# A change to a kernel

A Trainium2 kernel in Tile. Each change is traced through the code before it is run; then its result is given, and at the end why.

## The inputs

From the reference program:

~~~python
D_MODEL = 1024
BATCH = 1
SEQ = 1024
DEPTH = 1
GRID_W = 64
N_HEADS = 8
HEAD_DIM = 64
ATTN_WIDTH = N_HEADS * HEAD_DIM
CONV_WIDTH = D_MODEL // 2
CONV_K = 3
WIN_ROWS_MAX = 8
WIN_COLS = 16
Q_COL_BLOCK = 16
KEY_COL_SPAN = 32
D_FF = 4 * D_MODEL
EPS = 1e-6
NEG_INF = -1e30
PROJ_SPLITS = [ATTN_WIDTH, ATTN_WIDTH, ATTN_WIDTH, CONV_WIDTH, CONV_WIDTH, CONV_WIDTH, D_MODEL]
PROJ_WIDTH = 3 * ATTN_WIDTH + 3 * CONV_WIDTH + 2 * D_MODEL
kernel_name = "hybrid_natten2d_shortconv_gated_encoder"
_drawn_inputs = setup_inputs
def setup_inputs(seed: int = 0) -> dict:
    key = jax.random.key(seed)
    ks = jax.random.split(key, 16)
    f32 = jnp.float32
    def nrm(k, shape, scale):
        return jax.random.normal(k, shape, f32) * scale
    return {
        "x": nrm(ks[0], (BATCH, SEQ, D_MODEL), 1.0),
        "norm1_g": 1.0 + nrm(ks[1], (DEPTH, D_MODEL), 0.02),
        "w_in": nrm(ks[2], (DEPTH, D_MODEL, PROJ_WIDTH), D_MODEL ** -0.5),
        "q_norm_g": 1.0 + nrm(ks[3], (DEPTH, HEAD_DIM), 0.02),
        "k_norm_g": 1.0 + nrm(ks[4], (DEPTH, HEAD_DIM), 0.02),
        "rpb": nrm(ks[5], (DEPTH, N_HEADS, 2 * WIN_ROWS_MAX - 1, 2 * WIN_COLS - 1), 0.5),
        "conv_w": nrm(ks[6], (DEPTH, CONV_K, CONV_WIDTH), CONV_K ** -0.5),
        "w_attn_branch": nrm(ks[7], (DEPTH, ATTN_WIDTH, D_MODEL), ATTN_WIDTH ** -0.5),
        "w_conv_branch": nrm(ks[8], (DEPTH, CONV_WIDTH, D_MODEL), CONV_WIDTH ** -0.5),
        "w_o": nrm(ks[9], (DEPTH, D_MODEL, D_MODEL), D_MODEL ** -0.5),
        "norm2_g": 1.0 + nrm(ks[10], (DEPTH, D_MODEL), 0.02),
        "w_mlp_in": nrm(ks[11], (DEPTH, D_MODEL, D_FF), D_MODEL ** -0.5),
        "w_mlp_out": nrm(ks[12], (DEPTH, D_FF, D_MODEL), D_FF ** -0.5),
    }
def setup_inputs(seed=0):
    import zlib
    import numpy as np
    out = dict(_drawn_inputs(seed))
    spreads = {}
    factors = {'norm1_g': 2.842, 'q_norm_g': 22.906, 'k_norm_g': 28.354, 'norm2_g': 12.19, 'rpb': 34.065}
    for name, (base, spread) in spreads.items():
        noise = np.random.default_rng([zlib.crc32(name.encode()), seed]).standard_normal(out[name].shape)
        drawn = base * np.exp(spread * noise) if base else spread * noise
        out[name] = __import__('jax').numpy.asarray(drawn.astype(out[name].dtype))
    for name, factor in factors.items():
        out[name] = (out[name] * factor).astype(out[name].dtype)
    return out
~~~

## The kernel

This version passes the check below. Parts that the changes do not touch are left out, as marked.

~~~python
from contextlib import ExitStack
from itertools import islice
import numpy as np
import concourse.bass as bass
import concourse.tile as tile
from concourse import mybir
from concourse._compat import with_exitstack
F32 = mybir.dt.float32
F16 = mybir.dt.float16
BF16 = mybir.dt.bfloat16
I32 = mybir.dt.int32
AF = mybir.ActivationFunctionType
OP = mybir.AluOpType
# ... lines 14 to 22 left out
def plan():
# ... lines 24 to 29 left out
    for n in range(8):
        p.append((("S" if n else "G", n), block("w_in", [(3072 + 128 * n, 128), (4096 + 128 * n, 128)], 4)))
        if n % 2 == 0:
            p += branch(n // 2)
    p += [(("O", j), block("w_o", [(512 * j, 512)])) for j in range(2)]
    for q in range(16):
        p.append((("1", q), block("w_1", [(128 * q, 128), (2048 + 128 * q, 128)], 4)))
    for s in range(4):
        p.append((("2", s), [("w_2", 4 * s + k, 2, [(c, 512)]) for c in (0, 512) for k in (0, 2)]))
        p.append((("X", s), [("w_2", 16 + 4 * s + k, 2, [(c, 512)]) for c in (0, 512) for k in (0, 2)]))
    return p
@with_exitstack
def encoder_block(ctx: ExitStack, tc: tile.TileContext, x, weights, cols, gqk, rel, masks, out):
    nc = tc.nc
    V, A, G, T, SP = nc.vector, nc.scalar, nc.gpsimd, nc.tensor, nc.sync
    base = ctx.enter_context(tc.tile_pool(name="base", bufs=1))
    rawp = ctx.enter_context(tc.tile_pool(name="rawp", bufs=5))
    wsp = ctx.enter_context(tc.tile_pool(name="wsp", bufs=2))
    dram = ctx.enter_context(tc.tile_pool(name="dram", bufs=1, space=bass.MemoryType.DRAM))
    psum = ctx.enter_context(tc.tile_pool(name="psum", bufs=2, space=bass.MemoryType.PSUM))
# ... lines 50 to 52 left out
        return psum.tile([128, 512], F32, name="ps_" + tag, tag=tag, bufs=banks[tag])
    def bank16(tag):
        return psum.tile([128, 1024], F16, name="ps16_" + tag, tag=tag, bufs=banks[tag])
# ... lines 56 to 65 left out
            assert kind != "keep"
            a[1] = a[0]
        a[1] += n
        return slice(a[1] - n, a[1])
    def keep(n=1):
        return cols_of("keep", n)
    def tmp(n=1):
        return cols_of("tmp", n)
    def at(c, i, n=1):
        return slice(c.start + i, c.start + i + n)
    def mul(a, b, out=None):
        out = out or tmp(a.stop - a.start)
        V.tensor_tensor(sc[:, out], sc[:, a], sc[:, b], op=OP.mult)
        return out
    def pow2(mx, top, s, inv, floor=True, more=0):
        if floor:
            V.tensor_scalar(sc[:, mx], sc[:, mx], 1e-30, None, op0=OP.max)
            yield
        V.tensor_scalar(sci[:, inv], sci[:, mx], EXP, None, op0=OP.bitwise_and)
        yield
        V.tensor_scalar(sci[:, s], sci[:, inv], -1.0, float((254 + top) << 23), op0=OP.mult, op1=OP.add)
        V.tensor_scalar(sci[:, inv], sci[:, inv], 1.0, float(-(top + more) * (1 << 23)), op0=OP.mult, op1=OP.add)
        yield
    fg, bg = [], []
    WAIT = "w"
    def advance(g):
        try:
            return next(g) or True
        except StopIteration:
            return False
    def step(n=1):
        for _ in range(n):
            for g in list(fg):
                if not advance(g):
                    fg.remove(g)
    def tick(n=1):
        for _ in range(n):
            i = 0
            while i < len(bg):
                r = advance(bg[i])
                if not r:
                    bg.pop(i)
                elif r == WAIT and side[0]:
# ... lines 109 to 114 stand in the diff
    def flush():
        forced[0] = True
        while bg:
# ... lines 118 to 124 stand in the diff
            yield WAIT
    def built(*chs):
        forced[0] = True
        while not all(ch.split for ch in chs):
            tick()
            step()
        forced[0] = False
    ones, turn = base.tile([128, 132], BF16, name="ones"), [0]
    V.memset(ones, 1.0)
    def ones_col():
        turn[0] = (turn[0] + 1) % 4
        return ones[:, 128 + turn[0]:129 + turn[0]]
    def all_sum(a, out, bk, floor, lag=1):
        T.matmul(bk[:, 0:1], ones[:, 0:128], a, start=True, stop=True)
        yield
        yield from apart(units[0], lag)
        V.tensor_scalar(sc[:, out], bk[:, 0:1], floor, None, op0=OP.max)
        yield
    def unit(mms, post=None, steps=0, ticks=0):
        for ps, l, r, a, b in mms:
            T.matmul(ps, l, r, start=a, stop=b)
        units[0] += 1
        work[0] += len(mms) * mms[0][0].shape[-1]
        settle()
        if post:
            late.append(post)
        for i in range(max(steps, ticks)):
            if i < steps:
                step()
            if i < ticks:
                tick()
    def settle():
        while late:
            late.pop(0)()
    wpool = {"ws": wsp}
    loads, loaded, done, vhome, held, limit = [], [0], [0], [], [0], [10 ** 6]
    def load_into(t, ch, p):
        m = ch.widths[p][0] * ch.widths[p][1]
        SP.dma_start(t, bass.AP(tensor=weights.tensor, offset=weights.offset + ch.offs[p], ap=[[m, 128], [1, m]]))
    def load_upto(n):
        while loaded[0] < min(n - held[0], limit[0], len(loads)):
            ch, p = loads[loaded[0]]
            loaded[0] += 1
            t = rawp.tile([128, 1024], F32, name="raw")
            load_into(t[:, :ch.widths[p][0] * ch.widths[p][1]], ch, p)
            ch.raw.append(t)
    class Chunk:
        def __init__(self, kind, widths, tag, rows, half, more):
            self.kind, self.bank = kind, {"V": "o", "Q": "o", "K": "s", "C": "d"}.get(kind)
            self.tag, self.rows, self.widths, self.more = tag, rows, widths, more
            self.offs = []
            self.raw, self.ready, self.half = [], more > 0, half
            self.split = False
        def prep(self):
            n = len(self.widths)
            nk = sum(k for k, _ in self.widths)
            rm, a, b, s = (cols_of("prep", i) for i in (nk, 1, 1, 1))
            self.inv = keep()
            tot = sum(k * w for k, w in self.widths)
            if self.kind in "QKCG" or self.half:
                self.parts = vhome[0][:, 1] if self.half else wsp.tile([128, 2, tot], F16, name="w16_ws", tag="ws")
                for p, (k, w) in enumerate(self.widths):
                    while len(self.raw) <= p:
# ... lines 188 to 193 stand in the diff
                V.tensor_tensor(c, sc[:, a], sc[:, gm2], op=OP.mult)
                if not self.half:
                    yield from apart(units[0], 2 if self.kind == "Q" else 3)
                yield from all_sum(c, b, bank(self.bank) if self.bank else anybank(), 1e-36, not self.half)
                yield from pow2_half(b, 14, s, self.inv, more=self.more)
            else:
                yield from self.largest(rm, a, b)
                yield from pow2(b, 14, s, self.inv, False, more=self.more)
            V.tensor_scalar(sc[:, rm], sc[:, self.rows], sc[:, s], None, op0=OP.mult)
            yield
            while done[0] < self.first or self.tag not in wpool:
                yield WAIT
            if self.half is not None:
                if not self.half:
                    vhome.append(wsp.tile([128, 2, 2, tot], F16, name="w16_v", tag="ws"))
                self.parts = vhome[0][:, self.half]
            elif self.kind not in "QKCG":
                self.parts = wpool[self.tag].tile([128, 2, tot], F16, name="w16_" + self.tag, tag=self.tag)
            f = o = 0
            todo = []
            for p, (k, w) in enumerate(self.widths):
                todo.append((p, [(i * w, w, rm.start + o + i) for i in range(k)], f))
                f += k * w
                o += k
            prev = None
            for it in todo + [None]:
                if prev:
                    p, parts, f = prev
                    for o, m, c in parts:
                        hi, lo = (self.parts[:, w, f + o:f + o + m] for w in range(2))
                        V.scalar_tensor_tensor(lo, self.raw[p][:, o:o + m], sc[:, c:c + 1], hi,
# ... lines 225 to 233 stand in the diff
                prev = it
                self.split = it is None
                yield
        def largest(self, rm, a, b):
            o = 0
            for p, (k, w) in enumerate(self.widths):
                while len(self.raw) <= p:
# ... lines 241 to 246 stand in the diff
                yield WAIT
            mul(rm, self.rows, rm)
            yield
            V.tensor_reduce(sc[:, a], sc[:, rm], axis=AX, op=OP.max, apply_absolute_value=True)
            c = ones_col()
            V.tensor_copy(c, sc[:, a])
            if self.kind != "V":
                yield from apart(units[0], 3 if self.kind != "O" else 1 + (self is cO[1]))
            yield from all_sum(c, b, bank(self.bank) if self.bank else anybank(), 1e-30, self.kind != "V")
    def push(*chunks):
        for ch in chunks:
            bg.append(ch.prep())
    rowsA, rowsB, rowsM = keep(4), keep(4), keep(8)
    consts = keep(28)
    g1, g2, gm2 = at(consts, 0, 8), at(consts, 20, 8), keep()
    rows = {"A": lambda j: rowsA, "B": lambda j: rowsB, "O": lambda j: rowsM}
    chunks, offset = {}, 0
    for (kind, j), pieces in plan():
        ch = chunks[kind, j] = Chunk(kind, [(nk, sum(n for _, n in cs)) for _, _, nk, cs in pieces],
                                     {"A": "wa", "B": "wb"}.get(kind, "ws"), rows.get(kind, lambda j: g1)(j),
                                     j if kind == "V" else None, 9 if kind in "VQKCGS" else 0)
        ch.first = len(loads)
        for p, (k, w) in enumerate(ch.widths):
            ch.offs.append(offset)
            if kind != "X" and (kind, j) != ("1", 0) and (kind, j, p) != ("1", 1, 1):
                loads.append((ch, p))
            offset += 128 * k * w
    cG, cS = chunks["G", 0], {n: chunks["S", n] for n in range(1, 8)}
    cV, cConv, cA, cB, cO, c1, c2, c2x = ([chunks[k, j] for j in range(n)] for k, n in
                                              (("V", 2), ("C", 4), ("A", 4), ("B", 4), ("O", 2),
                                               ("1", 16), ("2", 4), ("X", 4)))
    cQ, cK = chunks["Q", 0], chunks["K", 0]
    cG.bank = cA[0].bank = cB[0].bank = "d"
    pqk, pln = ExitStack(), ExitStack()
    wqk = pqk.enter_context(tc.tile_pool(name="pqk", bufs=2, side="right"))
    w1p = pln.enter_context(tc.tile_pool(name="pln", bufs=2, side="right"))
    xt = base.tile([128, 8, D], F32, name="xt", tag="Q")
    u16 = base.tile([128, 4, 2, D], F16, name="u16", tag="K")
    def load_x(b):
        SP.dma_start(xt[:, b], x[b * 128:(b + 1) * 128, :])
    gq = wqk.tile([128, 2, HD], F32, name="gq", bufs=1)
    warm = tmp()
    V.memset(sc[:, warm], 1.0)
# ... lines 290 to 305 left out
    V.tensor_scalar(ident, idi, 0.0, None, op0=OP.is_equal)
    UT = base.tile([128, 2, 8, S], F16, name="uT", tag="U")
    VT = base.tile([128, 8, 2, 512], F16, name="vT", tag="V")
# ... lines 309 to 314 left out
        yield from pow2(m, top, s, inv, floor=False)
# ... lines 316 to 339 left out
    def norm(xin, sq, u, y):
        ss = tmp()
        A.activation(sq, xin, AF.Square, accum_out=sc[:, ss])
        yield
        yield from rstd(ss, D, y, 9)
        A.activation(u[:, 0], xin, AF.Copy, scale=sc[:, y])
        yield
        V.scalar_tensor_tensor(u[:, 1], xin, sc[:, y], u[:, 0], op0=OP.mult, op1=OP.subtract)
    def ln_trans(u16, b, dst):
        for s in range(2):
# ... lines 350 to 354 left out
            if s == 0:
                A.activation(o, i, AF.Copy)
# ... lines 357 to 364 left out
    def tok_mms(ps, act, b, ch, nk, w, c, n=512):
        return group(ps, [(act(sa, k)[:, b * 128:(b + 1) * 128], ch.parts[:, sw, k * w + c:k * w + c + n])
                          for k in range(nk) for sa, sw in PASSES])
    def ch_mms(ps, act, half, ch, nk, w, c):
        return group(ps, [(ch.parts[:, sw, k * w + c:k * w + c + 128], act(sa, k)[:, half * 512:half * 512 + 512])
# ... lines 370 to 378 left out
    def sforms():
        for mark, n, split in SFORM:
            yield from apart(mark, 0)
            pair = xt[:, n:n + 5:4]
            if not split:
                assert turned[0] >= n + 5
                for b in (n, n + 4):
                    A.activation(xt[:, b], xt[:, b], AF.Copy, scale=sc[:, at(ys, b)])
                z = [xt[:, b, c:c + 512] for b in (n, n + 4) for c in (0, 512)]
                for o, a, b, op in ((3, 2, 3, OP.subtract), (2, 0, 2, OP.subtract),
                                    (0, 3, 0, OP.subtract), (1, 1, 0, OP.add)):
# ... lines 390 to 394 left out
            A.activation(v4[:, :, :, 0], f, AF.Copy)
            yield
            V.tensor_tensor(v4[:, :, :, 1], f, v4[:, :, :, 0], op=OP.subtract)
            fg.append(sform_store(n, v))
    def sform_store(n, v):
        yield from apart(units[0], 1)
        A.dma_start(GS[:, n], v)
        formed[0] = n + 1
    def ln_step(b, n=1):
        for _ in range(n):
            advance(ln[b])
# ... lines 406 to 410 left out
    def v_unit(b, j, steps, ticks):
        ps = bank("ds"[b % 2])
        n, c = (512, 0) if j is None else (256, 256 * j)
        def post():
            hi, lo = (VT[:, b, s, c:c + n] for s in range(2))
            A.activation(hi, ps[:, :n], AF.Copy, scale=2.0 ** -20)
            V.scalar_tensor_tensor(lo, ps[:, :n], 2.0 ** -20, hi, op0=OP.mult, op1=OP.subtract)
# ... lines 418 to 422 left out
    tick()
    ln_step(1)
    tick(3)
    ln_step(0)
    ln_step(1)
    tick(4)
# ... lines 429 to 437 left out
    tick(2)
# ... lines 439 to 442 left out
    tick(1)
    v_unit(1, 0, 0, 0)
    tick(7)
# ... lines 446 to 448 left out
    tick(2)
    ln_step(3, 5)
    fg.append(qk_gain())
    fg.append(sforms())
    for p in range(11):
# ... lines 454 to 456 left out
        if p == 1:
            step()
            tick(2)
        elif p and p < 6:
            v_unit(p % 3, p // 3, 1, 2)
        elif p > 5:
# ... lines 463 to 484 left out
    def qk_vec(ps, inv, kind, res):
        qs = wqk.tile([128, 512], F32, name="qs", bufs=3)
        sq = wqk.tile([128, 512], F32, name="sq", bufs=1)
        A.activation(qs, ps, AF.Copy, scale=sc[:, inv])
# ... lines 489 to 505 left out
        A.activation(t[:, :, 0], q4, AF.Copy)
        yield
        V.tensor_tensor(t[:, :, 1], q4, t[:, :, 0], op=OP.subtract)
        res.append(t)
    q16 = {}
    todo = [("q", b) for b in range(8)] + [("k", b) for b in range(8)]
    def finish_qk(n):
        kind, b = todo[n]
        while not q16[n]:
            step()
        dst = QD.rearrange("p a e w t -> p (a e w) t") if kind == "q" else KD
        SP.dma_start_transpose(dst[:, :, b * 128:(b + 1) * 128], q16.pop(n)[0].rearrange("p h w r d -> p (h w r d)"))
    for n, (kind, b) in enumerate(todo):
# ... lines 519 to 523 left out
        def post(ps=ps, kind=kind, n=n, ch=ch):
            fg.append(qk_vec(ps, ch.inv, kind, q16[n]))
        unit(tok_mms(ps, actU, b, ch, 8, 512, 0), post, 4, 6 if 4 < n < 8 else 3)
        if n == 3:
            forced[0] = True
            while formed[0] < 4:
                step()
            forced[0] = False
# ... lines 532 to 537 left out
            wbias = pbias.enter_context(tc.tile_pool(name="pbias", bufs=2))
            mk = wbias.tile([128, 2, 384], BF16, name="mk", bufs=1)
            SP.dma_start(mk, masks)
            cneg, cinv = keep(), keep()
            V.tensor_scalar(sc[:, cneg], sc[:, isgq], -(2.0 ** -15), None, op0=OP.mult)
            V.tensor_scalar(sc[:, cinv], sc[:, sgq], 2.0 ** 15, None, op0=OP.mult)
            bias = {0: bias_load(0)}
        if n >= 3:
            finish_qk(n - 3)
        if n in (5, 6):
            bias_make(*bias[0], n - 5)
        if b == 7:
            flush()
    settle()
    conv_ready = {}
    def conv_start(j):
        ch = cConv[j]
        ch.cwj = cols_of("prep", 3)
        V.tensor_scalar(sc[:, ch.cwj], sc[:, at(consts, 8 + 3 * j, 3)], sc[:, ch.inv], None, op0=OP.mult)
    conv_start(0)
    push(cConv[1])
    first = [bank("o"), bank("o")]
    for half in range(2):
        unit(ch_mms(first[half], actU, half, cConv[0], 8, 384, 0), None, 8, 4)
        finish_qk(13 + half)
    while not q16[15]:
        step()
    settle()
    finish_qk(15)
    settle()
    drain()
    pqk.close()
    p2 = ExitStack()
    w2p = p2.enter_context(tc.tile_pool(name="p2", bufs=2))
    def perm(t, half=None):
        v = t.rearrange("p (r b c) -> p b r c", r=16, b=8)
        return v if half is None else v[:, 4 * half:4 * half + 4]
    def conv_post(j, g, half, ps, d):
        ch = cConv[j]
        p3 = ps.rearrange("p (b r c) -> p b r c", b=4, r=16)
        if g == 0:
            if half == 0:
                d["z"] = w2p.tile([128, S + 2], F32, name="z", bufs=1)
# ... lines 581 to 590 stand in the diff
            return
        while not d.get("taps"):
# ... lines 593 to 617 stand in the diff
        yield from pow2_half(m, 14, s, inv)
# ... lines 619 to 626 stand in the diff
            G.tensor_tensor(bl[:, b:b + 2], pv[:, b:b + 2], bh[:, b:b + 2], op=OP.subtract)
    def conv_mms(first):
        for j in range(4):
            if j:
                flush()
                conv_start(j)
            if 0 < j < 3:
                push(cConv[j + 1])
            elif j == 3:
                side[0] = True
                push(cG, cA[0], cB[0])
            d = {}
            for g in range(3):
                for half in range(2):
                    if j == 0 and g == 0:
                        ps = first[half]
                    else:
                        ps = bank("d")
                        yield from ch_mms(ps, actU, half, cConv[j], 8, 384, 128 * g)
                    conv_q.append(conv_post(j, g, half, ps, d))
    conv_q, conv_live, conv_tail = [], [], []
    for k in range(4):
# ... lines 649 to 654 stand in the diff
        while conv_live and not advance(conv_live[0]):
            conv_live.pop(0)
        for _ in range(n):
            if conv_tail and not advance(conv_tail[0]):
                conv_tail.pop(0)
    steps = [(p, i, e) for p in range(4) for i in range(8) for e in range(2)]
    N = len(steps)
    st, obank = {}, {}
    def rng(i):
        lo, hi = max(i - 1, 0), min(i + 1, 7)
        return lo, hi - lo + 1
    def at_qk(s):
        p, i, e = steps[s]
        lo, nb = rng(i)
        ps = bank("s")
        for w in range(2):
            T.matmul(ps[:, :nb * 128], QD[:, p, e, w, i * 128:(i + 1) * 128],
                     KD[:, 2 * p + e, lo * 128:(lo + nb) * 128], start=w == 0, stop=w == 1)
        st[s] = {"ps": ps, "n": nb * 128}
    def at_max(s):
        p, i, e = steps[s]
        d = st[s]
        t, m = bias[p]
        if 0 < i < 7:
            bm = m[:, e]
        else:
            bm = (t[:, e, 1:3] if i == 0 else t[:, e, 0:2]).rearrange("p b k -> p (b k)")
        z = d["z"] = w2p.tile([128, 384], F32, name="sz", bufs=5)
        d["mx"] = tmp()
        V.tensor_tensor_reduce(z[:, :d["n"]], d["ps"][:, :d["n"]], bm, sc[:, cneg], 3.0e38, OP.add, OP.min,
                               accum_out=sc[:, d["mx"]])
    def at_exp(s):
        d = st[s]
        if s % 2 == 0:
            d["sums"] = tmp(2)
        d["sm"] = at(st[s - s % 2]["sums"], s % 2)
        z = d["z"][:, :d["n"]]
        A.activation(z, z, AF.Exp, scale=-1.0, bias=sc[:, d["mx"]], accum_out=sc[:, d["sm"]])
    def at_recip(s):
        r = tmp(2)
        V.reciprocal(sc[:, r], sc[:, st[s]["sums"]])
        V.tensor_scalar(sc[:, r], sc[:, r], 2.0 ** 14, None, op0=OP.mult)
        st[s]["r"], st[s + 1]["r"] = at(r, 0), at(r, 1)
    def at_hi(s):
        d = st[s]
        n, e = d["n"], s % 2
        P = d["P"] = w2p.tile([128, 1536], F16, name="P16", bufs=3) if e == 0 else st[s - 1]["P"]
        d["hi"], d["lo"] = (P[:, (2 * e + w) * n:(2 * e + w + 1) * n] for w in range(2))
        A.activation(d["hi"], d["z"][:, :n], AF.Copy, scale=sc[:, d["r"]])
    def at_lo(s):
        d = st[s]
        V.scalar_tensor_tensor(d["lo"], d["z"][:, :d["n"]], sc[:, d["r"]], d["hi"], op0=OP.mult, op1=OP.subtract)
    def at_turn(s):
        d = st[s]
        PT = d["PT"] = w2p.tile([128, 12, 128], F16, name="PT", bufs=4)
        SP.dma_start_transpose(PT[:, :4 * d["n"] // 128], d["P"][:, :4 * d["n"]])
    def at_pv(s):
        p, i, _ = steps[s]
        lo, nb = rng(i)
        if i % 4 == 0:
            obank[p, i // 4] = bank("o")
        O = obank[p, i // 4]
        seq = [(k, sp, sv) for k in range(nb) for sp, sv in PASSES]
        for n, (k, sp, sv) in enumerate(seq):
            for e in range(2):
                hd = (2 * p + e) * HD
                T.matmul(O[64 * e:64 * e + 64, (i % 4) * 128:(i % 4 + 1) * 128],
                         VT[:, lo + k, sv, hd:hd + HD], st[s]["PT"][:, (2 * e + sp) * nb + k],
# ... lines 723 to 747 stand in the diff
        if ok(1):
            at_max(k - 1)
        if ok(4):
            at_hi(k - 4)
        if k % 2 and ok(3):
            at_recip(k - 3)
        if ok(5):
            at_lo(k - 5)
        if k % 2 == 0 and ok(6):
            at_turn(k - 6)
        if ok(1):
# ... lines 759 to 775 stand in the diff
    built(cG)
    p2.close()
    pbias.close()
    p3 = ExitStack()
    wpool["wa"] = wpool["wb"] = p3.enter_context(tc.tile_pool(name="wab", bufs=2))
    w3p = p3.enter_context(tc.tile_pool(name="p3", bufs=2))
    M = (base.tile([128, 8, S], F16, name="mH", tag="K"), base.tile([128, 8, S], F16, name="mL", tag="V"))
    actA = lambda s, k: QD[:, k, 0, s]
    actB = lambda s, k: BT[:, s, k]
    s4T = w3p.tile([128, 2, 4, 512], F16, name="s4T", bufs=1)
    free = lambda o: (lambda s: QD[:, o + s, 1].rearrange("p w t -> p (w t)").rearrange("p (k t) -> p k t", k=4))
    FORM = [lambda s: UT[:, s, 0:4, 0:512], lambda s: UT[:, s, 4:8, 0:512], lambda s: UT[:, s, 0:4, 512:1024],
            lambda s: UT[:, s, 4:8, 512:1024], free(0), free(2), lambda s: s4T[:, s]]
    actS = lambda f, s, k: FORM[f](s)[:, k]
    def turn_s(i, f):
        for n in range(4):
            for s in range(2):
                SP.dma_start_transpose(FORM[f](s)[:, :, 128 * n:128 * n + 128], GS[:, n, (3, 0, 2, 1)[i], s])
    for i, f in ((1, 4), (2, 5), (3, 6)):
        turn_s(i, f)
    def sum_of(sm):
        b, a = cols_of("prep", 1), ones_col()
        V.tensor_reduce(sc[:, b], sc[:, sm], axis=AX, op=OP.add)
        V.tensor_copy(a, sc[:, b])
        return a, work[0]
    def scale_of(am, more, n=3):
        a, mark = am
        yield from apart(mark, n * 6144, work)
        b, s, inv = cols_of("prep", 1), cols_of("prep", 1), keep()
        yield from all_sum(a, b, anybank(), 1e-36)
        yield from pow2_half(b, 14, s, inv, more)
        return s, inv
    def rows_scaled(ch, g):
        for i in range(2):
            while len(ch.raw) <= i:
                yield WAIT
            for k in range(4):
                v = ch.raw[i].rearrange("p (n k c) -> p k n c", n=2, k=4)[:, k]
                A.activation(v, v, AF.Copy, scale=sc[:, at(g, 4 * i + k)])
            yield
    def forms_sum(ch, t, gap):
        sm = cols_of("prep", 2)
        for i in range(2):
            while len(ch.raw) <= i:
                yield WAIT
# ... lines 821 to 827 left out
        ch.sum = sum_of(sm)
        yield
    def parts(todo, s, then):
        prev = None
        for n, it in enumerate(todo + [None]):
            if prev:
                o, w = prev
                V.scalar_tensor_tensor(o(1), w, sc[:, s], o(0), op0=OP.mult, op1=OP.subtract)
                then(n - 1)
            if it:
                o, w = it
                A.activation(o(0), w, AF.Copy, scale=sc[:, s])
            prev = it
            yield
    def forms_split(ch, t, s, P):
        def then(n):
            if n == 1 and ch is not c1[0]:
# ... lines 845 to 848 left out
        yield from parts([((lambda i, a=a, b=b: P[:, a:b, i]), w) for a, b, w in todo], s, then)
    def prep_s(n):
# ... lines 851 to 854 left out
        s, ch.inv = yield from scale_of(ch.sum, 9, 2)
        while done[0] < ch.first:
            yield WAIT
# ... lines 858 to 861 left out
    def seven(P, act, c0, c1, posts, steps, ticks, order=(1, 6, 5, 4, 2, 7, 3)):
        ps = {}
        at_w = P if callable(P) else lambda w, i, k: P[:, w, i, k * 128:k * 128 + 128]
        for i in order:
            f, w = SEVEN[i]
            ps[i] = anybank()[:, c0:c1]
            post = posts.get(i)
            unit(group(ps[i], [(at_w(w, sw, k), act(f, sa, k)[:, c0:c1])
                               for k in range(4) for sw, sa in PASSES]),
                 post and (lambda post=post: post(ps)), steps, ticks)
    def m_split(n, m, s):
        A.activation(M[0][:, n], m, AF.Copy, scale=sc[:, s])
        yield
        V.scalar_tensor_tensor(M[1][:, n], m, sc[:, s], M[0][:, n], op0=OP.mult, op1=OP.subtract)
# ... lines 876 to 881 left out
    def gate_units(n, tail=None):
        sg = w3p.tile([128, 4, 512], F32, name="sg")
        z = [sg[:, i] for i in range(4)]
        if n == 0:
            for g in range(2):
                for half in range(2):
                    ps = anybank()
                    unit(ch_mms(ps, actU, half, cG, 8, 256, 128 * g),
                         lambda ps=ps, g=g, half=half: A.activation(z[2 * half + g], ps, AF.Sigmoid,
                                                                    scale=sc[:, cG.inv]), 3, 4)
            return sg
        def post7(ps):
            V.tensor_tensor(z[2], ps[7], z[1], op=OP.add)
            V.tensor_tensor(z[1], ps[5], z[1], op=OP.subtract)
            V.tensor_tensor(z[3], ps[5], z[2], op=OP.subtract)
            V.tensor_tensor(z[2], ps[4], z[2], op=OP.add)
            if tail:
                A.activation(sg[:, 2:], sg[:, 2:], AF.Sigmoid, scale=sc[:, cS[n].inv])
                tail(sg, 1)
        def post3(ps):
            V.tensor_tensor(z[1], ps[3], z[1], op=OP.add)
            c = 2 if tail else 4
            A.activation(sg[:, :c], sg[:, :c], AF.Sigmoid, scale=sc[:, cS[n].inv])
            if tail:
                tail(sg, 0)
        seven(cS[n].P, actS, 0, 512, {
            1: lambda ps: A.activation(z[0], ps[1], AF.Copy),
# ... lines 909 to 920 left out
    for n in range(8):
        built(cG if n == 0 else cS[n])
        if n < 7:
            bg.append(prep_s(n + 1))
        m = w3p.tile([128, 2, 512], F32, name="m", bufs=1)
        mf = m.rearrange("p a t -> p (a t)")
        if n < 7:
# ... lines 928 to 938 left out
            late.append(lambda n=n, mf=mf: fg.append(m_done(n, mf)))
        else:
            push(cO[0])
            tick(4)
            y = w3p.tile([128, 4, 512], F32, name="gsum", bufs=1)
            branch_units(n, lambda g, half, ps, iv: A.activation(y[:, 2 * half + g], ps, AF.Copy, scale=iv))
# ... lines 945 to 957 left out
            fg.append(bound())
            def last(sg, half):
# ... lines 960 to 963 left out
                A.activation(M[0][:, 7, t], m[:, half], AF.Copy, scale=sc[:, s7])
                V.scalar_tensor_tensor(M[1][:, 7, t], m[:, half], sc[:, s7], M[0][:, 7, t],
                                       op0=OP.mult, op1=OP.subtract)
            gate_units(7, last)
            u2T = base.tile([128, 4, 2, 4, 512], F16, name="u2T", tag="U")
            c1[0].raw = [u2T[:, 3, i].rearrange("p k t -> p (k t)").bitcast(F32) for i in range(2)]
            for i in range(2):
                load_into(c1[0].raw[i], c1[0], i)
# ... lines 972 to 975 left out
            load_into(r21, c1[1], 1)
# ... lines 977 to 979 left out
    side[0] = False
# ... lines 981 to 988 left out
    def sums(f, sub):
        z = [f[:, i] for i in range(7)]
        for o, a, b, op in ((5, 0, 2, OP.subtract), (2, 2, 3, OP.subtract), (4, 2, 0, OP.subtract), (6, 1, 4, OP.add)):
# ... lines 992 to 998 left out
    def row_scale(col, n=1):
        y = tmp(n)
        for _ in rstd(at(ssq, col, n), D, y, 9):
            pass
        return y
    def normal(b, y):
        A.activation(fv[0][:, 2 * (b // 4):2 * (b // 4) + 2].rearrange("p a t -> p (a t)"), X1[:, b], AF.Copy,
                     scale=sc[:, y])
# ... lines 1007 to 1020 left out
    def high(n, part):
        for a, b, v in pieces(n, part):
            A.activation(v[:, :, 0], fv[0][:, a:b], AF.Copy)
    def low(n, part):
        for a, b, v in pieces(n, part):
            V.tensor_tensor(v[:, :, 1], fv[0][:, a:b], v[:, :, 0], op=OP.subtract)
# ... lines 1027 to 1029 left out
    def form_sums():
        for _ in sums(fv[0], V):
# ... lines 1032 to 1035 left out
    def gate(i):
        while pe_done[0] < i - 2:
            yield
    def need(i):
        while i not in ready:
            assert bg
            forced[0] = True
            tick()
            step()
        forced[0] = False
    P1 = {}
    def sums1(q):
        ch = c1[q]
# ... lines 1049 to 1052 left out
        elif q % 2 == 0:
# ... lines 1054 to 1059 left out
    def prep1(q):
        ch = c1[q]
        s, ch.inv = yield from scale_of(ch.sum, 9, 1)
# ... lines 1063 to 1071 left out
    limit[0] = c1[2].first
    def prep_m():
        ch = c1[1]
        while not ch.raw:
            yield WAIT
# ... lines 1077 to 1082 left out
        ch.sum = sum_of(sm)
        yield
        s, ch.inv = yield from scale_of(ch.sum, 9, 1)
        scaled.append(s)
    def forms_m():
        (w11, w12), (w21, w22) = ([c1[1].raw[i].rearrange("p (n m) -> p n m", n=2)[:, j] for j in range(2)]
                                  for i in range(2))
        s = scaled[0]
        three = [rawp.tile([128, 1024], F32, name="raw").bitcast(F16).rearrange("p (f i c) -> p f i c", f=2, i=2)
                 for _ in range(3)]
        spare.extend(three[:2])
        two = three[2]
        held[0], limit[0] = 3, c1[2].first + 1
# ... lines 1096 to 1106 left out
        def hi(f):
            A.activation(place(f, 0), k4(src[f]), AF.Copy, scale=sc[:, s])
        def lo(f):
            V.scalar_tensor_tensor(place(f, 1), k4(src[f]), sc[:, s], place(f, 0), op0=OP.mult, op1=OP.subtract)
        def add(o, a, b):
            V.tensor_tensor(o, a, b, op=OP.add)
        hi(0), hi(2), hi(1), lo(0), add(w11, w11, w12), lo(2)
# ... lines 1114 to 1116 left out
        add(w22, w22, w11), lo(1), hi(5), add(w21, w21, w22), hi(6)
# ... lines 1118 to 1120 left out
        hi(3), hi(4)
# ... lines 1122 to 1126 left out
        held[0], limit[0] = 1, c1[3].first
# ... lines 1128 to 1130 left out
    def proj(b, half, acts=None, mms=None):
# ... lines 1132 to 1138 left out
        else:
            mms.append((mm, fin))
    def wait(n):
        for _ in range(n):
# ... lines 1143 to 1146 left out
    bg.extend([first1(), prep_m()])
    side[0] = True
# ... lines 1149 to 1172 left out
    g1, tk = do(advance, chain), do(tick)
    tail(0, 1, do(tick, 14))
    assert 0 in ready
    tail(4, 1, sq(0), do(tick, 10))
# ... lines 1177 to 1180 left out
    tail(2, 1, do(high, 0, 1), sq(5), do(low, 0, 0), do(begin, 1), do(low, 0, 1))
    tail(6, 1, sq(2), form_sums, do(high, 1, 0))
    y = []
    tail(3, 0, sq(6), do(low, 1, 0), lambda: y.append(row_scale(4, 2)), do(high, 1, 1),
         lambda: (normal(2, at(y[0], 0)), normal(6, at(y[0], 1))), do(low, 1, 1))
    tail(7, 0, sq(3, 0), form_sums, do(high, 2, 0), do(high, 2, 1))
    tail(3, 1, sq(7, 0), do(low, 2, 0), g1, do(low, 2, 1))
    side[0] = False
    tail(7, 1, sq(3, 1), g1, lambda: normal(3, row3(3)), g1)
    fv[1] = wsp.tile([128, 7, 2, 512], F16, name="v16", tag="ws")
    def last_pair():
# ... lines 1192 to 1197 left out
        low(3, 0)
        yield from wait(3)
        bg.append(sums1(2))
        bg.extend(prep1(q) for q in range(2, 16))
        yield from wait(6)
        low(3, 1)
        limit[0] = 10 ** 6
        load_upto(done[0] + 5)
    fg.append(last_pair())
    pe_done[0] = 0
    AS, live = {}, set()
    c1w = c1
    bsum, R = [keep(4 if i else 5) for i in range(4)], [(keep(), keep()) for _ in range(4)]
    r_ready = [False] * 4
    def h_done(q, c0=0, c1=512, wait1=0, wait2=0):
        f = AS[q] if c1 < 512 else AS.pop(q)
        v = f[:, :, c0:c1]
        yield from wait(wait1)
        A.activation(v[:, 0:4], v[:, 0:4], AF.Relu)
        yield
        A.activation(v[:, 0:4], v[:, 0:4], AF.Square, scale=sc[:, c1w[q].inv],
                     accum_out=sc[:, at(bsum[q // 4], 4 if c1 < 512 else q % 4)])
        yield
        yield from wait(wait2)
        if q > 1:
            yield from sums(v, G)
        else:
            for _ in sums(v, V):
                pass
        if c1 < 512:
            return
        SP.dma_start(HS[q // 4][:, :, q % 4], f)
        live.remove(q)
        if q % 4 == 3:
            m = tmp()
            V.tensor_reduce(sc[:, m], sc[:, bsum[q // 4]], axis=AX, op=OP.max)
            yield
            yield from pow2(m, 14, *R[q // 4])
            r_ready[q // 4] = True
    def quad(q, c0=0, c1=512):
        need(q)
        if c0 == 0:
            while q - 2 in live:
                step()
            live.add(q)
            AS[q] = w4p.tile([128, 7, 512], F32, name="as", tag="as")
        ps = {}
        z = [AS[q][:, i, c0:c1] for i in range(7)]
        if q == 2:
            z[4:6] = extra
        def post6(ps):
            V.tensor_tensor(z[5], ps[6], z[4], op=OP.add)
            if c0:
                post5(ps)
        def post5(ps):
            V.tensor_tensor(z[1], ps[5], z[5], op=OP.subtract)
        def post7(ps):
            V.tensor_tensor(z[6], ps[7], z[5], op=OP.add)
            V.tensor_tensor(z[2], ps[4], z[6], op=OP.add)
            V.tensor_tensor(z[3], ps[5], z[6], op=OP.subtract)
        def post3(ps):
            V.tensor_tensor(z[1], ps[3], z[1], op=OP.add)
# ... lines 1260 to 1266 stand in the diff
            2: lambda ps: V.tensor_tensor(z[0], ps[2], z[4], op=OP.add),
            7: post7, 3: post3}, 2 if c1 == 512 else 3, 5, (1, 2, 5, 4, 6, 7, 3) if c0 else (1, 6, 5, 4, 2, 7, 3))
    def whole(q):
        quad(q)
        pe_done[0] = q + 1
    quad(0, 0, 256)
    quad(1, 0, 256)
    while pair_done[0] < 4:
        step()
    quad(0, 256, 512)
    pe_done[0] = 1
    quad(1, 256, 512)
    pe_done[0] = 2
    held[0] = 0
    for q in range(2, 14):
        whole(q)
    OPS, X2 = {}, {}
    later = {}
    def w2x_load(s):
        pool = later["pool"] if s == 1 else wsp
        X2[s] = pool.tile([128, 4, 1024], F32, name="w2x", tag="w2x" if s == 1 else "ws", bufs=1 if s == 1 else 2)
        for i in range(4):
            load_into(X2[s][:, i], c2x[s], i)
    def h_load(n):
        s, f = n // 7, ORDER[n % 7][0]
        later["h", n] = later["hf"][:, n % 4]
        SP.dma_start(later["h", n], HS[s][:, f])
    ORDER = ((0, "w11"), (4, "t2"), (1, "w21"), (5, "t3"), (2, "t1"), (3, "t4"), (6, "w22"))
    def prep2(s):
        raw, x2 = c2[s].raw, X2[s]
        w11, w12 = raw[0:2], raw[2:4]
        w21, w22 = [x2[:, i] for i in range(2)], [x2[:, i] for i in range(2, 4)]
        while not r_ready[s]:
            yield
        Rs, iR = R[s]
        sm = cols_of("prep", 6)
        if s == 0:
            yield from gate(16)
            OPS[16] = TAGS[16 % 3][0].tile([128, 2, 2, 2048], F16, name="ops", tag=TAGS[16 % 3][1])
            j = OPS[16][:, 0, 0].bitcast(BF16)
        else:
            j = later["junk"]
        for i in range(4):
            A.activation(j[:, :1024], raw[i], AF.Square, scale=sc[:, iR], accum_out=sc[:, at(sm, i)])
            yield
        for i in range(2):
            A.activation(j, x2[:, 2 * i:2 * i + 2].rearrange("p a c -> p (a c)"), AF.Square, scale=sc[:, iR],
# ... lines 1314 to 1331 left out
        for o, (f, name) in enumerate(ORDER):
# ... lines 1333 to 1339 left out
            while ("h", n) not in later:
# ... lines 1341 to 1343 left out
            hf = later.pop(("h", n)).rearrange("p k t -> p (k t)")
            A.activation(P[:, 1, 0], hf, AF.Copy, scale=sc[:, Rs])
            yield
            V.scalar_tensor_tensor(P[:, 1, 1], hf, sc[:, Rs], P[:, 1, 0], op0=OP.mult, op1=OP.subtract)
            w = {"w11": w11, "t1": w11, "t3": w12, "w21": w21, "w22": w22}.get(name) or [T2[:, i] for i in range(2)]
            for i2 in range(2):
                A.activation(P[:, 0, 0, 1024 * i2:1024 * i2 + 1024], w[i2], AF.Copy, scale=sc[:, fw])
            yield
            for i2 in range(2):
                sl = slice(1024 * i2, 1024 * i2 + 1024)
                V.scalar_tensor_tensor(P[:, 0, 1, sl], w[i2], sc[:, fw], P[:, 0, 0, sl], op0=OP.mult, op1=OP.subtract)
# ... lines 1355 to 1360 left out
            elif name == "t2":
# ... lines 1362 to 1364 left out
            elif name == "t3":
# ... lines 1366 to 1368 left out
            elif name == "t1":
                done[0] += 4
                load_upto(done[0] + 5)
                if s < 3:
                    w2x_load(s + 1)
                    bg.append(prep2(s + 1))
# ... lines 1375 to 1382 left out
    bg.append(first2())
    bg.append(prep2(0))
# ... lines 1385 to 1390 left out
    while live:
# ... lines 1392 to 1402 left out
    def combine(j, o):
# ... lines 1404 to 1407 left out
        elif o == 1:
            V.tensor_tensor(a6, a6, a1, op=OP.add)
            yield
            G.tensor_tensor(x12, x12, a6, op=OP.subtract)
        else:
            V.tensor_tensor(a7, a7, a6, op=OP.add)
            yield
            G.tensor_tensor(x22, x22, a7, op=OP.subtract)
# ... lines 1416 to 1418 left out
    for n in range(28):
        s, o = n // 7, n % 7
        need(16 + n)
        P = OPS.pop(16 + n)
        inv = c2[s].inv
        for j in range(4):
            bk = anybank()
            for c, m in ((0, 256), (256, 256)) if n == 27 and j == 3 else ((0, 512),):
                ps = bk[:, c:c + m]
                def post(ps=ps, j=j, o=o, s=s, c=c, m=m, inv=inv):
                    if o in SUM:
                        t = acc[SUM[o]][:, j]
                        if s == 0:
                            A.activation(t, ps, AF.Copy, scale=sc[:, inv])
                        else:
                            V.scalar_tensor_tensor(t, ps, sc[:, inv], t, op0=OP.mult, op1=OP.add)
                        if s == 3:
                            fg.append(combine(j, o))
                        return
                    before = {2: 0, 4: 3, 5: 3, 6: 1}[o]
                    while s == 3 and (j, before) not in combined:
# ... lines 1440 to 1466 left out
def kernel(x, norm1_g, w_in, q_norm_g, k_norm_g, rpb, conv_w, w_attn_branch, w_conv_branch, w_o,
# ... lines 1468 to 1475 left out
    arrays["weights"] = np.concatenate([
        np.concatenate([a[w][0][128 * k0:128 * (k0 + nk), c:c + n].reshape(nk, 128, n).transpose(1, 0, 2)
                        .reshape((128, nk, n) if kind not in "1S" else (128, nk * n, 1)) for c, n in cs],
                       2 if kind not in "1S" else 1).reshape(-1) for (kind, _), pieces in plan() for w, k0, nk, cs in pieces])
# ... lines 1480 to 1503 left out
~~~

## The check

Each version is built for the chip and then run in the instruction-level simulator with its race detector on. The run must end, and the outputs must be finite and agree with the reference within bounds. A version can fail by a data race, a semaphore race, a deadlock, NaN or inf, wrong values, a read of memory that it has not written, or a refusal by the build. The simulator fills memory that was never written with NaN and refuses most reads of bytes that still belong to an earlier tile. Tile gives a tile its slot at its first write; tiles of one tag take their slots in the order in which the code first writes them, while other ready work may be reordered; a deadlock over slots is found when the kernel is built.

## Change 1, to the kernel above

~~~diff
--- before.py
+++ after.py
@@ -109,6 +109,23 @@
                     i += 1
                 else:
                     break
+    debt = [0, 0]
+    def spend(v=0, a=0):
+        debt[0] += v
+        debt[1] += a
+    def fill():
+        i = 0
+        while i < len(bg):
+            r = advance(bg[i])
+            if not r:
+                bg.pop(i)
+            elif r != WAIT:
+                return True
+            elif not side[0]:
+                return False
+            else:
+                i += 1
+        return False
     def drain():
         while fg:
             step()
@@ -118,7 +135,7 @@
             tick()
             step()
         forced[0] = False
-    late, units, forced, side, splitting = [], [0], [False], [False], [False]
+    late, units, forced, side = [], [0], [False], [False]
     work = [0]
     def apart(mark, n=3, of=units):
         while of[0] < mark + n and not forced[0]:
@@ -188,6 +205,7 @@
                         yield WAIT
                     A.activation(self.parts[:, 1, :k * w].bitcast(BF16), self.raw[p][:, :k * w], AF.Square,
                                  accum_out=sc[:, at(rm, p)])
+                    spend(0, 400 + k * w * 7 // 8)
                     yield
                 V.tensor_reduce(sc[:, a], sc[:, at(rm, 0, n)], axis=AX, op=OP.add)
                 c = ones_col()
@@ -225,9 +243,10 @@
                                                op0=OP.mult, op1=OP.subtract)
                     done[0] += 1
                     load_upto(done[0] + 5)
-                splitting[0] = True
+                    spend(sum(m + 180 for _, m, _ in parts), 0)
                 if it:
                     p, parts, f = it
+                    spend(0, sum(m * 7 // 8 + 200 for _, m, _ in parts))
                     for o, m, c in parts:
                         A.activation(self.parts[:, 0, f + o:f + o + m], self.raw[p][:, o:o + m], AF.Copy,
                                      scale=sc[:, c:c + 1])
@@ -241,6 +260,7 @@
                     yield WAIT
                 V.tensor_reduce(sc[:, at(rm, o, k)], self.raw[p][:, :k * w].rearrange("p (k w) -> p k w", k=k),
                                 axis=AX, op=OP.max, apply_absolute_value=True)
+                spend(k * w + 180)
                 o += k
                 yield
             while not self.ready:
@@ -581,10 +601,12 @@
                 G.memset(d["z"][:, 0:1], 0.0)
                 G.memset(d["z"][:, S + 1:S + 2], 0.0)
             A.activation(perm(d["z"][:, 1:S + 1], half), p3, AF.Copy, scale=sc[:, ch.inv])
+            spend(0, 700)
             return
         if g == 1:
             zn = perm(d["z"][:, 1:S + 1], half)
             V.tensor_tensor(zn, p3, zn, op=OP.mult)
+            spend(700)
             if half == 1:
                 d["cv"] = w2p.tile([128, S], F32, name="cv", bufs=1)
                 conv_tail.append(conv_taps(ch, d))
@@ -593,25 +615,30 @@
             yield
         cv = d["cv"]
         V.tensor_tensor(perm(cv, half), p3, perm(cv, half), op=OP.mult)
+        spend(700)
         if half == 1:
             conv_tail.append(conv_split(j, cv))
     def conv_taps(ch, d):
         z, cv, c = d["z"], d["cv"], ch.cwj
         A.activation(cv, z[:, 0:S], AF.Copy, scale=sc[:, at(c, 0)])
+        spend(0, 1100)
         yield
         yield
         V.scalar_tensor_tensor(cv, z[:, 1:S + 1], sc[:, at(c, 1)], cv, op0=OP.mult, op1=OP.add)
+        spend(1200)
         yield
         G.tensor_scalar(z[:, 2:], z[:, 2:], sc[:, at(c, 2)], 1.0, op0=OP.mult, op1=OP.mult)
         yield
         for c in range(0, S, 256):
             G.tensor_tensor(cv[:, c:c + 256], cv[:, c:c + 256], z[:, c + 2:c + 258], op=OP.add)
+        yield
         yield
         d["taps"] = True
     def conv_split(j, cv):
         ch = cConv[j]
         m, s, inv = tmp(), tmp(), tmp()
         A.activation(BT[:, 1, j].bitcast(BF16), cv, AF.Square, accum_out=sc[:, m])
+        spend(0, 1250)
         yield
         V.tensor_scalar(sc[:, m], sc[:, m], 1e-36, None, op0=OP.max)
         yield
@@ -619,8 +646,10 @@
         mul(inv, ch.inv, at(rowsB, j))
         G.tensor_scalar(cv, cv, sc[:, s], 1.0, op0=OP.mult, op1=OP.mult)
         yield
+        yield
         bh, bl = (BT[:, w, j].rearrange("p (b r c) -> p b r c", b=8, r=16) for w in range(2))
         A.activation(bh, perm(cv), AF.Copy)
+        spend(0, 1100)
         yield
         pv = perm(cv)
         for b in range(0, 8, 2):
@@ -649,6 +678,9 @@
         V.tensor_scalar(sc[:, at(rowsA, k)], sc[:, cV[k // 2].inv], 2.0 ** 20, None, op0=OP.mult)
     for ch in cA:
         ch.ready = True
+    SPAN = 2250
+    def room():
+        return max(debt) < SPAN
     def conv_step(n):
         conv_live.extend(conv_q)
         conv_q.clear()
@@ -723,25 +755,32 @@
                          start=n == 0, stop=n == len(seq) - 1)
         for e in range(2):
             del st[s + e]
-    def at_out(s):
+    def at_out(s, low):
         p, i, _ = steps[s]
         if i % 4 == 3:
             O = obank[p, i // 4]
             half = slice((i // 4) * 512, (i // 4 + 1) * 512)
             hi, lo_ = QD[:, p, 0, 0, half], QD[:, p, 0, 1, half]
-            A.activation(hi, O, AF.Copy, scale=2.0 ** -14)
-            V.scalar_tensor_tensor(lo_, O, 2.0 ** -14, hi, op0=OP.mult, op1=OP.subtract)
+            if not low:
+                A.activation(hi, O, AF.Copy, scale=2.0 ** -14)
+                spend(0, 650)
+            else:
+                V.scalar_tensor_tensor(lo_, O, 2.0 ** -14, hi, op0=OP.mult, op1=OP.subtract)
+                spend(700)
     conv = conv_mms(first)
     def emit(n):
         for ps, l, r, a, b in islice(conv, n):
             T.matmul(ps, l, r, start=a, stop=b)
-    for k in range(N + 15):
+    for k in range(N + 16):
         p, w = k // 16, k % 16
         if p < 3 and w == 3:
             bias[p + 1] = bias_load(p + 1)
         if p < 3 and w in (9, 11):
             bias_make(*bias[p + 1], (w - 9) // 2)
+            spend(600)
         ok = lambda d: 0 <= k - d < N
+        debt[:] = [max(0, v - SPAN) for v in debt]
+        spend(1450, 1400)
         if ok(0):
             at_qk(k)
         emit(4)
@@ -759,17 +798,17 @@
             at_exp(k - 1)
         units[0] += 1
         conv_step(1)
-        splitting[0] = False
-        tick(1)
-        if not splitting[0]:
-            tick(1)
+        for _ in range(3):
+            if not room() or not fill():
+                break
         emit(4 if k % 8 == 0 else 3)
         if k % 2 == 1 and ok(11):
             at_pv(k - 11)
-        if k % 2 == 0 and ok(14):
-            at_out(k - 14)
+        if ok(14 + k % 2):
+            at_out(k - 14 - k % 2, k % 2)
     emit(1000)
     while conv_live or conv_tail or conv_q:
+        debt[:] = [0, 0]
         conv_step(1)
     for ch in cB:
         ch.ready = True
@@ -1260,7 +1299,7 @@
             if q == 0:
                 fg.append(h_done(q, c0, c1, 3, 4 if c0 else 24))
             elif c1 == 512:
-                fg.append(h_done(q, 0, c1, *((2, 6) if q == 1 else ())))
+                fg.append(h_done(q, 0, c1, *((2, 6) if q == 1 else (2, 0) if q == 2 else ())))
         seven(P1[q], actU2, c0, c1, {
             1: lambda ps: A.activation(z[4], ps[1], AF.Copy),
             6: post6, 5: None if c0 else post5,
~~~

### Trace

1. Hunks, in order.
- `debt`, `spend`, `fill`: Python bookkeeping, plus a new driver for the `bg` generators.
- `splitting` is dropped from its definition and from its uses.
- `spend` calls in `prep`, `largest`, `conv_post`, `conv_taps` and `conv_split`: no instruction.
- One extra `yield` in `conv_taps` before `taps`; one in `conv_split` after the GpSimd scaling of `cv`.
- `SPAN`, `room`.
- `at_out(s, low)`: the hi write and the lo write of QD from an "o" bank move to two successive k.
- Loop `N + 15` becomes `N + 16`; `tick(1)` once or twice becomes up to three `fill()` under `room()`.
- `h_done` for q == 2 gets `wait1=2, wait2=0`.

2. Names. `debt` and `spend` stand in the enclosing function before any generator runs. `room` reads `SPAN`, set just above it. `parts` entries are `(o, m, c)`, so `sum(m + 180 for _, m, _ in parts)` unpacks three. No printed line still uses `splitting`; left-out lines cannot be checked. The diff removes the definition, its set, its clear and its test, which form a whole.

3. `fill`. `advance` gives `"w"`, True or False. A finished generator is popped and the scan goes on; a non-WAIT yield returns True; WAIT with `side[0]` False returns False; otherwise i grows. Each pass pops, returns or increments, so it ends. Can a throttled `bg` starve something? Debt starts each k at max(0, v-2250), then gains 1450 and 1400, so it falls by about 800 per k when nothing else runs and room returns. Whatever remains is forced: `conv_mms` calls `flush()` before `conv_start(j)`, which reads `ch.inv`, and `built(cG)` forces cG's prep before G is used.

4. `at_out` indices. Even k: s = k-14, low 0. Odd k: s = k-15, the same even s one trip later. First hit is s=6 (p 0, i 3): hi at k=20, lo at k=21. A middle one is s=14: k=28 and 29. The last is s=126 (p 3, i 7): k=140 and 141, both below N+16 = 144. Every hi has its lo, and lo reads hi from QD as traced just before.

5. Does the "o" bank survive one more trip? PV for s=6 is traced at k=17. The next bank is first written for s=8 at k=19, before `at_out` at k=20 even in the old code, so at least two slots likely exist. The third bank is first written for s=16 at k=27, and the last read of the first bank is at k=21. In general that is 16p+27 against 16p+21, and 16p+35 against 16p+29. Six trips separate them.

6. Does lo overwrite QD still needed? It writes `QD[:, p, 0, 1, half]`; queries i=0..3 of that p are read by k=16p+7, those of half 1 by k=16p+15. The write comes at 16p+21 or later. The first reader as `actA` is after the loop.

7. `conv_taps`. If it is appended in conv_step t0, it runs A at t0, V at t0+2, GpSimd at t0+3 and t0+4, and sets `taps` at t0+6 (before, t0+5). `conv_live` is advanced before `conv_tail`, so the g=2 posts read their "d" banks at t0+7. Is a "d" bank rewritten first in traced order? With 24 matmuls per group (8 k times three passes, an assumption as PASSES is not printed) and 57 per eight trips:
- j=0: g=2 half 0 starts at matmul 48, second emit of k=6, so t0=7 and the read is at k=14. The next groups start at matmul 96 (k=13, first emit) and 120 (k=16, second emit).
- Under two slots the old read at k=13's conv_step also comes after k=13's first emit, so the passing code likely had more than two; with three, k=16 is after k=14.
- j=1: start k=26 second emit, t0=27, read k=34; the third-next group is matmul 264 at k=37.
- j=2: start k=47 first emit, read k=54; matmul 408 is at k=57.
- j=3: start k=67, read k=74; conv has no further group.
The added trip fits in each case.

8. Chunk sums also take "d" banks. cConv[2] is pushed at k=13 and its sum can be delayed by `room()`. Were it unread together with g=2 half 0 and half 1, three tiles are out, and the next group's first matmul comes only after `flush()` has forced the sum's read. That holds for j=2 and j=3 alike. From k=53 cG and cA[0] may sum, and cB cannot, since `cB` gets `ready` after the loop. Both sums open during k=70..74 would make four live "d" tiles. cG is first in `bg`, its squares are charged at 400 + k*w*7//8 against about 850 free per k, which puts its sum near the early sixties, and its read is due one unit later. The bank counts are left out, so this is the narrow place, though not shown to fail.

9. Column lifetimes. In `conv_split`, `s` and `inv` are last used at or before the GpSimd scaling; the new yield follows that, so no tmp column lives longer. `prep` columns are drawn per chunk, not per trip: `cwj` of j=3 sees only cG, cA[0] and cB[0] allocate until its taps. Ring sizes are left out, but the set is that of the old order. `ones_col` has four places and at most three of these chunks hold one.

10. `cv` and `z`, bufs=1. The first write of the next `cv` is in the next `conv_taps`, which waits in `conv_tail` behind `conv_split`; that split begins at k=14 and has the trips until t0=27. The next `z` is first written by the g=0 post, behind the g=2 posts that wait for `taps`. Both orders come from the queues, not the timing. `BT` reads wait on the drain loop, which clears `conv_tail`; resetting `debt` there changes nothing.

11. Weight slots. cG's "ws" tile is first written after j=3 begins, when cConv[2]'s matmuls are all traced; cConv[3] took cConv[1]'s likewise. cA[0] waits on `self.tag not in wpool`.

12. `h_done` q=2. Two more steps before Relu. `quad(4)` loops `while q - 2 in live: step()`, so slot reuse of "as" waits for `live.remove(2)`. `bsum[0]` column 2 is accumulated two trips after the two waits; `h_done(3)` starts seven units (14 steps) later. The `extra` scratch is separate from `v`, and `sums` rewrites z[4] and z[5] itself. It closes.

13. No new operand form, engine or tile appears, so the build's operand rules and space are untouched. Forecast: the pass holds. The riskiest access is the g=2 conv read of a "d" bank one trip later, closed by the counts in step 7 and by `flush()` ahead of each `conv_start(j)`; a slot deadlock there is the remaining risk.

Verdict before the run: it passes the check (chance of passing: 85 in 100).

### Result

The version passed the check.

## Why change 1 passed

A near version deadlocked:

~~~text
DeadlockException: Deadlock detected!
Tile ps_d_1920 (needed by I-1921, InstMatmult from kernel.py::773) is waiting for a slot of tag 'd' of pool 'psum' (bufs=3); all of that tag's slots are held by ps_d_1651, ps_d_1714, ps_d_1820.
If the tiles on a line above must be live at the same time, raise bufs= for their tag or give some of them another tag.
  line 1538, in kernel: with tile.TileContext(nc) as tc:
~~~

From that version to this one:

~~~diff
--- before.py
+++ after.py
@@ -688,5 +688,5 @@
             conv_live.pop(0)
         for _ in range(n):
-            if room() and conv_tail and not advance(conv_tail[0]):
+            if conv_tail and not advance(conv_tail[0]):
                 conv_tail.pop(0)
     steps = [(p, i, e) for p in range(4) for i in range(8) for e in range(2)]
~~~

The tightest place is PSUM tag "d" while the conv product waits for its taps. The first g=2 post sits in `while not d.get("taps")` and the second queues behind it in `conv_live`, each keeping its "d" bank unread, and only `conv_tail` sets `taps`. Here `if conv_tail and not advance(conv_tail[0])` advances it on every trip, whatever the debt. With 24 matmuls per group, g=2 half 0 of j=0 is first written at k=6 and read at k=14. The fourth conv group's tile, counting that one as the first, is first written by the second emit of k=16. For j=1 the pair is k=34 against 37, for j=2 k=54 against 57.

The near version put `room() and` before that test. Carried debt could then refuse a tail trip, and three refusals use up the margin. Emission of matmuls was not throttled alike.

Its message says that tag 'd' has bufs=3, that three `ps_d` tiles hold all the slots, and that an `InstMatmult` needs `ps_d_1920`. Counted from the hunk headers, line 773 is the `T.matmul` in `emit`; the holders likely include g=2 banks whose read is traced later. The matmul waits for a slot; that read stands behind it in traced order. The slot rule comes from the message and the stated build rules, the order from the code.

On a chip. No chip run of this version is shown, and a pass in the simulator leaves that open.

The trace in hindsight. The forecast was right. Step 7 decided it: its traced order and its trips recount correctly, and the near message confirms bufs=3. Its trips hold only because the tail is ungated, a line it did not quote; step 3 tested `room()` only as a brake on `bg`. Step 7 assumed 24 matmuls per group, PASSES being left out. Step 8 guessed cG's sum "near the early sixties". The pass settles its doubt about four live "d" tiles as to slots. Steps 9 and 12 leaned partly on left-out ring sizes and the left-out body of `wait`; the check found no fault there. Step 4 is false in its last figures: `steps` has 4 * 8 * 2 = 64 entries, so the last hit is s=62 (p 3, i 7), with hi at k=76 and lo at k=77, below N+16 = 80, and not s=126 at k=140 and 141 below 144. Its conclusion that every hi has its lo still holds.

To carry over. When a change throttles background generators by a budget, check that a generator whose progress lets PSUM banks be read is either not throttled while the matmuls taking new banks of that tag go on, or forced in time, as `flush()` forces `bg` here; count first writes against reads for the tag's bufs.
